# Transformer block: S5, pooling, attention and convolution branches, cross-attention, MLP

A Trainium2 kernel in Tile, and a series of changes to it. Each change is traced through the code, then its result is given.

The kernel keeps 512 tokens as the free dimension of `[P, L]` tiles and runs each projection as TensorE matmuls over 128-row slices, with operands split into high and low F32R parts. Four branches (S5 scan, windowed pooling, causal attention, convolution) feed `w_out`; cross-attention over a memory and a squared-ReLU MLP follow. `attn_pair` handles two heads per call, and the down projection runs 8 chunks of seven block products each, with sums kept in `acc` and the normalised rows written by `tail_out`. Buffers come from tagged pools, where the tiles of one tag share its slots. Tile derives the waits between engines and the hand-over of slots from the reads and writes of each tile.

## The inputs

The reference program's inputs, by name, type and shape:

~~~text
x: float32 [1, 512, 2048]
mem: float32 [1, 256, 2048]
rel_bias: float32 [32, 8]
mem_norm_g: float32 [2048]
norm_mix_g: float32 [1, 2048]
w_in: float32 [1, 2048, 3584]
s5_lam_re: float32 [1, 32, 64]
s5_lam_im: float32 [1, 32, 64]
s5_log_dt: float32 [1, 32]
s5_b_re: float32 [1, 32, 64, 16]
s5_b_im: float32 [1, 32, 64, 16]
s5_c_re: float32 [1, 32, 16, 64]
s5_c_im: float32 [1, 32, 16, 64]
s5_d: float32 [1, 512]
s5_w_glu: float32 [1, 512, 512]
pool_w: float32 [1, 4, 128, 128]
pool_scale: float32 [1, 512]
conv_w_dw: float32 [1, 31, 512]
conv_b_dw: float32 [1, 512]
conv_ln_g: float32 [1, 512]
conv_ln_b: float32 [1, 512]
conv_w_pw: float32 [1, 512, 512]
grp_norm_g: float32 [1, 2048]
w_out: float32 [1, 2048, 2048]
norm_x_g: float32 [1, 2048]
w_xq: float32 [1, 2048, 512]
w_xk: float32 [1, 2048, 512]
w_xv: float32 [1, 2048, 512]
w_xo: float32 [1, 512, 2048]
norm_mlp_g: float32 [1, 2048]
w_up: float32 [1, 2048, 8192]
w_down: float32 [1, 8192, 2048]
norm_final_g: float32 [2048]
~~~

## The kernel

This version passes the check below. Parts that the changes do not touch are left out, as marked.

~~~python
import math
from contextlib import ExitStack
import numpy as np
import concourse.bass as bass
import concourse.tile as tile
from concourse import mybir
from concourse._compat import with_exitstack
from concourse.masks import make_identity
F32 = mybir.dt.float32
F32R = mybir.dt.float32r
I32 = mybir.dt.int32
AF = mybir.ActivationFunctionType
OP = mybir.AluOpType
AX = mybir.AxisListType
PSUM = bass.MemoryType.PSUM
DRAM = bass.MemoryType.DRAM
P = 128
L = 512
D = 2048
KT = D // P
GW = 512
NG = 4
EPS = 1e-6
NEG = -1e30
HEADS = 8
MEM = 256
XH = 4
DFF = 8192
FC = 8
TAPS = 31
WINS = (2, 4, 8, 16)
PAD = 32
VEC = {}
# ... lines 34 to 39 left out
NVEC = _n
SIN_C = [(-1.0) ** k * math.pi ** (2 * k + 1) / math.factorial(2 * k + 1) for k in range(8)]
COS_C = [(-1.0) ** k * math.pi ** (2 * k) / math.factorial(2 * k) for k in range(9)]
EXP_C = [1.0 / math.factorial(k) for k in range(9)]
TWO_PI = 6.283185
# ... lines 45 to 48 left out
def trunk(ctx, tc, A, out):
    nc = tc.nc
    V, S, T, G, Q = nc.vector, nc.scalar, nc.tensor, nc.gpsimd, nc.sync
    URGENT = 100000
    def urgent():
        return tc.high_priority(offset=URGENT)
    def pool(name, bufs=1, **kw):
        return ctx.enter_context(tc.tile_pool(name=name, bufs=bufs, **kw))
    cp = pool("consts")
    wa = ExitStack()
    wp = wa.enter_context(tc.tile_pool(name="weights", bufs=1))
    ap = wa.enter_context(tc.tile_pool(name="acts", bufs=1))
    ps = pool("psum", space=PSUM)
    dr = pool("dram", space=DRAM)
    vec = cp.tile([P, NVEC], F32, name="vec")
    with tc.high_priority(offset=2 * URGENT):
        Q.dma_start(vec, A["vec"])
    def vc(key, i=0, n=1):
        o = VEC[key] + i
        return vec[:, o:o + n]
    ident = cp.tile([P, P], F32, name="ident")
    make_identity(nc, ident)
    ones = cp.tile([P, P], F32, name="ones")
    G.memset(ones, 1.0)
    cols = cp.tile([P, 4], F32, name="cols")
# ... lines 74 to 78 left out
    def psum_mm():
        t = ps.tile([P, L], F32, name="mm", bufs=3)
        return t
    def psum_two():
        return [ps.tile([P, L], F32, name="two", bufs=2) for _ in range(2)]
    def psum_acc():
        t = ps.tile([P, L], F32, name="acc", bufs=1)
        return t
    def psum_sm():
        t = ps.tile([P, L], F32, name="sm", bufs=2)
        return t
    def wload(w, kk):
        n = len(kk) * P
        with urgent():
            wr = wp.tile([P, 1024], F32, name="wr", bufs=2)
# ... lines 94 to 101 left out
            wh = wp.tile([P, 1024], F32R, name="wh", bufs=3)
            wl = wp.tile([P, 1024], F32R, name="wl", bufs=3)
# ... lines 104 to 107 left out
    def mm3(o, wh, wl, xh, xl, start, stop):
        T.matmul(o, wh, xh, start=start, stop=False)
        T.matmul(o, wh, xl, start=False, stop=False)
        T.matmul(o, wl, xh, start=False, stop=stop)
    def gemm(o, w, ks, xh, xl, first=True, last=True, unit=8, pre=None):
        for u in range(0, len(ks), unit):
            kk = ks[u:u + unit]
            h, l = pre if pre and u == 0 else wload(w, kk)
            for i, k in enumerate(kk):
                mm3(o, h[:, i * P:(i + 1) * P], l[:, i * P:(i + 1) * P], xh[k], xl[k],
                    first and u + i == 0, last and u + i == len(ks) - 1)
    def split(src, hname, lname, p, shape, bufs=None):
        kw = {} if bufs is None else {"bufs": bufs}
        h = p.tile(shape, F32R, name=hname, **kw)
        l = p.tile(shape, F32R, name=lname, **kw)
        S.activation(h, src, AF.Copy)
        V.tensor_tensor(l, src, h.bitcast(F32), op=OP.subtract)
        return h, l
    def split_g(src, h, l, g):
        S.activation(h, src, AF.Copy, scale=g)
        V.scalar_tensor_tensor(l, src, g, h.bitcast(F32), op0=OP.mult, op1=OP.subtract)
    def rsqrt(dst, src, scale, eps):
        n = src.shape[1]
        v = cp.tile([P, 4], F32, name="rq_v", bufs=2)
        b = cp.tile([P, 4], I32, name="rq_b", bufs=2)
        t = cp.tile([P, 4], F32, name="rq_t", bufs=2)
        y = cp.tile([P, 4], F32, name="rq_y", bufs=2)
# ... lines 135 to 144 left out
    def row_bcast(cols, o, n=L):
        for b in range(n // P):
            T.transpose(o[:, b * P:(b + 1) * P], cols[:, b:b + 1].to_broadcast([P, P]), ident)
    def col_sums(sq, alloc):
        c = alloc()
        for b in range(4):
            T.matmul(c[:, b:b + 1], sq[:, b * P:(b + 1) * P], ones[:, 0:1], start=True, stop=True)
        return c[:, :4]
    def sumsq(tiles):
        acc = cp.tile([P, L], F32, name="sqa", bufs=2)
        for i, t in enumerate(tiles):
            if i == 0:
                S.activation(acc, t, AF.Square)
            else:
                sq = cp.tile([P, L], F32, name="sqt")
                S.activation(sq, t, AF.Square)
                V.tensor_tensor(acc, acc, sq, op=OP.add)
        return acc
    def rs_cols(sq, scale, eps, post=None, alloc=psum_sm):
        c = col_sums(sq, alloc)
        rs = cp.tile([P, 4], F32, name="rs4", bufs=2)
        rsqrt(rs, c, scale, eps)
        if post is not None:
            V.tensor_scalar(rs, rs, post, None, op0=OP.mult)
        return rs
    def rs_psum(sq, scale, eps, post=None, alloc=psum_sm):
        rs = rs_cols(sq, scale, eps, post, alloc)
        o = alloc()
        row_bcast(rs, o)
        return o
    lc = ExitStack()
    pl = lc.enter_context(tc.tile_pool(name="conv", bufs=1, side="left", reuse_waits="tile"))
    rc = ExitStack()
    pa = rc.enter_context(tc.tile_pool(name="s5", bufs=1, side="right", reuse_waits="tile"))
    raw_n = [0]
    def raw():
        n = ("sA", "sA", "sB", "ss", "ss")[raw_n[0] % 5]
        raw_n[0] += 1
        t = pa.tile([P, 1024], F32, name=n, bufs=1 if n == "sB" else 2)
        return t
    sp_n = [0]
    scr = pa.tile([P, 1024], F32, name="scr")
    def sp():
        sp_n[0] += 1
        return scr[:, 16 * sp_n[0] - 16:16 * sp_n[0]]
    def poly(x, coef):
        acc = sp()
        V.tensor_scalar(acc, x, coef[-1], None, op0=OP.mult)
        for c in coef[-2:0:-1]:
            V.scalar_tensor_tensor(acc, acc, c, x, op0=OP.add, op1=OP.mult)
        V.tensor_scalar(acc, acc, coef[0], None, op0=OP.add)
        return acc
# ... lines 197 to 209 left out
    with tc.high_priority(offset=50000):
# ... lines 211 to 214 left out
        mag = pa.tile([P, 16], F32, name="mag")
# ... lines 216 to 223 left out
        thi = pa.tile([P, 16], F32R, name="thi")
# ... lines 225 to 251 left out
        craw = pa.tile([P, 16, 2, 16], F32, name="t1")
        Q.dma_start(craw, A["s5_c"])
        cpr = pa.tile([P, 16, 2, 16], F32, name="cpr")
        ctmp = pa.tile([P, 16, 16], F32, name="cs", bufs=2)
# ... lines 256 to 261 left out
        V.tensor_tensor(ctmp, craw[:, :, 1], frb, op=OP.mult)
        V.scalar_tensor_tensor(cpr[:, :, 1], cpr[:, :, 1], -1.0, ctmp, op0=OP.mult, op1=OP.subtract)
        cbuf = []
        for j in range(4):
            cb = pa.tile([P, 2, P], F32, name=f"cb{j}")
            G.memset(cb, 0.0)
            cbuf.append(cb)
        rot = []
        for n, step, nm in ((16, 32, "rot_a"), (32, 1, "rot_b")):
            it = pa.tile([P, 32], F32, name="it")
            G.iota(it[:, :n], pattern=[[step, n]], base=0, channel_multiplier=0, allow_small_or_imprecise_dtypes=True)
            f = pa.tile([P, 16, n], F32, name=nm)
            k = pa.tile([P, 16, 32], I32, name="t1")
            q = pa.tile([P, 16, 32], F32, name="t2")
# ... lines 276 to 279 left out
            V.tensor_copy(k, f)
            V.tensor_tensor(f, f, k, op=OP.subtract)
            V.tensor_tensor(f, f, q, op=OP.add)
            V.tensor_copy(k, f)
            V.tensor_tensor(f, f, k, op=OP.subtract)
            rot.append(f)
    XH_ = [None] * KT
    XL_ = [None] * KT
    def act_tiles(k):
        h = ap.tile([P, L], F32R, name=f"ah{k}")
        l = ap.tile([P, L], F32R, name=f"al{k}")
        return h, l
    rsx = cp.tile([P, L], F32, name="rsx")
    w_first = wload(A["w_in"][0], list(range(8)))
    with urgent():
# ... lines 295 to 300 left out
        sx = cp.tile([P, 8], F32, name="sx")
# ... lines 302 to 305 left out
        ssx = cp.tile([P, 4], F32, name="ssx")
        V.reduce_sum(ssx, sx.rearrange("p (a b) -> p a b", b=2), axis=AX.X)
        rx4 = cp.tile([P, 4], F32, name="rx4")
        rsqrt(rx4, ssx, 1.0 / D, EPS)
        pb = psum_sm()
        row_bcast(rx4, pb)
        S.activation(rsx, pb, AF.Copy)
    def proj(ct, o=None):
        if o is None:
            o = psum_mm()
        gemm(o, A["w_in"][ct], list(range(KT)), XH_, XL_, pre=w_first if ct == 0 else None)
        return o
    yn_d = {}
    YH, YL = [None] * KT, [None] * KT
    def norm_sums(tiles, pre=1.0, alloc=psum_sm):
        return rs_cols(sumsq(tiles), pre * pre / GW, EPS, None if pre == 1.0 else pre, alloc)
    def norm_apply(g, tiles, rs, spill=False, alloc=psum_sm):
        o = alloc()
        row_bcast(rs, o)
        for i, t in enumerate(tiles):
            k = 4 * g + i
            V.tensor_tensor(t, t, o, op=OP.mult)
            if spill:
                d = dr.tile([P, L], F32, name=f"yn{k}")
                G.dma_start(d, t)
                yn_d[k] = d
            else:
                YH[k], YL[k] = act_tiles(k)
                split_g(t, YH[k], YL[k], vc("grp_g", k))
    ya = [None] * 4
    us5 = {}
    def s5_in(c):
        o = proj(c, psum_acc() if c == 0 else None)
        with urgent():
            u = pa.tile([P, L], F32, name="s5u", bufs=2)
            V.tensor_tensor(u, o, rsx, op=OP.mult)
            us5[c] = u
            us5[c, 0], us5[c, 1] = split(u, "s5uh", "s5ul", pa, [P, L])
    st = {}
    b4d = []
    with urgent():
        b4, b4h, b4l = raw(), raw(), raw()
        Q.dma_start(b4, A["s5_b"])
        b4h = b4h.bitcast(F32R)
        S.activation(b4h, b4, AF.Copy)
        V.tensor_tensor(b4l.bitcast(F32R), b4, b4h.bitcast(F32), op=OP.subtract)
        for i, t in enumerate((b4h.bitcast(F32), b4l)):
            d = dr.tile([P, 1024], F32, name=f"b4d{i}")
            G.dma_start(d, t)
            b4d.append(d)
    def s5_load(s):
        b96 = pa.tile([96, 2 * P], F32R, name="b96", bufs=2)
        u96 = pa.tile([96, L], F32R, name="u96", bufs=2)
        sl = slice(32 * (s % 4), 32 * (s % 4) + 32)
        for i in range(3):
            d = slice(32 * i, 32 * i + 32)
            Q.dma_start(b96.bitcast(F32)[d], b4d[i % 2][sl, 256 * (s // 4):256 * (s // 4) + 256])
            Q.dma_start(u96.bitcast(F32)[d], us5[s // 4, i // 2].bitcast(F32)[sl])
        bu = psum_two()
        for r in range(2):
            T.matmul(bu[r], b96[:, r * P:(r + 1) * P], u96, start=True, stop=True)
        st[s, "bu"] = bu
    def s5_trig(s):
        fr = pa.tile([P, L], F32, name="t1")
        g2 = pa.tile([P, L], F32, name="t2")
# ... lines 371 to 374 left out
        ss = pa.tile([P, 2, L], F32, name="ss", bufs=2)
# ... lines 376 to 379 left out
        cs = pa.tile([P, L], F32, name="cs", bufs=2)
        S.activation(cs, fr, AF.Sin, bias=m_half_pi, scale=TWO_PI)
        st[s, "ss"], st[s, "cs"] = ss, cs
    def s5_in_rot(s):
        ss, bu = st[s, "ss"], st[s, "bu"]
        b = pa.tile([P, 2, L], F32, name="sB")
        for r in range(2):
            V.tensor_tensor(b[:, r], bu[r], ss[:, 1 - r], op=OP.mult)
        st[s, "b"] = b
    def s5_scan(s):
        ss, cs, bu, b = (st[s, k] for k in ("ss", "cs", "bu", "b"))
        a = pa.tile([P, 2, L], F32, name="sA", bufs=2)
# ... lines 392 to 407 left out
    def s5_out(s):
# ... lines 409 to 414 left out
        for hf in range(2):
            sl = slice(64 * hf, 64 * hf + 64)
            o = cb[sl, :, 32 * j + 16 * hf:32 * j + 16 * hf + 16]
            S.activation(o, cpr[sl, s], AF.Copy)
        for r in range(2):
            T.matmul(yps, cb[:, r], a[:, r], start=j == 0 and r == 0, stop=j == 3 and r == 1)
        if j == 3:
            c = s // 4
            y = pl.tile([P, L], F32, name=f"ya{c}")
            V.scalar_tensor_tensor(y, us5[c], vc("s5_d", c), yps, op0=OP.mult, op1=OP.add)
            ya[c] = y
    def s5_gelu(c):
        y = ya[c]
        S.activation(y, y, AF.Gelu_apprx_tanh)
    def s5_glu():
        gh, gl = [], []
        for c in range(0, 4, 2):
            h = pa.tile([P, 2, L], F32R, name="sA", bufs=2)
            l = pa.tile([P, 2, L], F32R, name="ss", bufs=2)
            for i in range(2):
                S.activation(h[:, i], ya[c + i], AF.Copy)
                V.tensor_tensor(l[:, i], ya[c + i], h[:, i].bitcast(F32), op=OP.subtract)
                gh.append(h[:, i])
                gl.append(l[:, i])
        for c in range(4):
            o = psum_mm()
            gemm(o, A["s5_w_glu"][c], list(range(4)), gh, gl)
            t = pa.tile([P, L], F32, name="t1" if c % 2 else "t2")
            S.activation(t, o, AF.Tanh, scale=0.5)
            V.scalar_tensor_tensor(ya[c], t, 1.0, ya[c], op0=OP.add, op1=OP.mult)
        norm_apply(0, ya, norm_sums(ya, 0.5), True)
    wdw = cp.tile([P, 4 * TAPS], F32, name="wdw")
    V.tensor_scalar(wdw, vc("w_dw", 0, 4 * TAPS), 0.5, None, op0=OP.mult)
    hc = [None] * 4
    hps = {}
    def conv_in(c):
        o = proj(12 + c)
        with urgent():
            gt = pl.tile([P, L], F32, name="gt")
# ... lines 454 to 456 left out
        with urgent():
            vt = pl.tile([P, L], F32, name="vt")
            V.tensor_tensor(vt, o, rsx, op=OP.mult)
            hp = pl.tile([P, L + PAD], F32, name="pad", bufs=4)
# ... lines 461 to 463 left out
    def conv_dw(cs):
        for c in cs:
            hc[c] = pl.tile([P, L], F32, name=f"hc{c}")
        for j in range(TAPS):
            o = PAD - TAPS + 1 + j
            for c in cs:
                w = wdw[:, c * TAPS + j:c * TAPS + j + 1]
                if j == 0:
                    V.tensor_scalar(hc[c], hps[c][:, o:o + L], w, vc("b_dw", c), op0=OP.mult, op1=OP.add)
                else:
                    V.scalar_tensor_tensor(hc[c], hps[c][:, o:o + L], w, hc[c], op0=OP.mult, op1=OP.add)
    sh_, sl_ = [], []
    def conv_ln():
        s = cp.tile([P, L], F32, name="sqa", bufs=2)
# ... lines 478 to 480 left out
        m = psum_mm()
        T.matmul(m, ones, s, start=True, stop=True)
        for c in range(4):
            V.scalar_tensor_tensor(hc[c], m, -1.0 / GW, hc[c], op0=OP.mult, op1=OP.add)
        o = rs_psum(sumsq(hc), 1.0 / GW, EPS, alloc=psum_mm)
        for c in range(4):
# ... lines 487 to 489 left out
            h, l = act_tiles(12 + c)
            S.activation(h, t, AF.Copy)
            V.tensor_tensor(l, t, h.bitcast(F32), op=OP.subtract)
            sh_.append(h)
            sl_.append(l)
    yc = []
    def conv_out():
        for c in range(4):
            o = psum_mm()
            gemm(o, A["conv_w_pw"][c], list(range(4)), sh_, sl_)
            t = pl.tile([P, L], F32, name=f"hc{c}")
            S.activation(t, o, AF.Copy)
            yc.append(t)
    yb = []
    def pool_group(g):
        w = WINS[g]
        o = proj(4 + g)
        with urgent():
            u = pl.tile([P, L + PAD], F32, name="pad", bufs=4)
# ... lines 509 to 511 left out
        while sh < w:
            nxt = pl.tile([P, L + PAD], F32, name="vt" if k % 2 else "gt")
# ... lines 514 to 519 left out
        V.tensor_tensor(cur[:, PAD:PAD + 16], cur[:, PAD:PAD + 16], vc("corr", 16 * g, 16), op=OP.mult)
        V.scalar_tensor_tensor(cur[:, PAD:], cur[:, PAD:], 1.0 / w, u[:, PAD:], op0=OP.mult, op1=OP.subtract)
        h, l = split(cur[:, PAD:], "pad", "pad", pl, [P, L], bufs=4)
        o2 = psum_sm()
        mm3(o2, wph[:, g], wpl[:, g], h, l, True, True)
        y = pl.tile([P, L], F32, name=f"hc{g}")
        S.activation(y, o2, AF.Copy, scale=vc("pool_s", g))
        yb.append(y)
    def pool_weights():
        wpr = raw()
        Q.dma_start(wpr[:, :L], A["pool_w"])
        h = cp.tile([P, 4, P], F32R, name="wph")
        l = cp.tile([P, 4, P], F32R, name="wpl")
        r = wpr[:, :L].rearrange("p (g m) -> p g m", g=4)
        S.activation(h, r, AF.Copy)
        V.tensor_tensor(l, r, h.bitcast(F32), op=OP.subtract)
        return h, l
    wph, wpl = pool_weights()
    qkv_d = {}
    def qkv(ct):
        o = proj(16 + ct)
        with urgent():
            t = pl.tile([P, L], F32, name="ev")
            if ct < 4:
                V.scalar_tensor_tensor(t, o, -0.125, rsx, op0=OP.mult, op1=OP.mult)
            else:
                V.tensor_tensor(t, o, rsx, op=OP.mult)
            d = dr.tile([P, L], F32, name=f"qkv{ct}")
            G.dma_start(d, t)
        qkv_d[ct] = d
    relp = pa.tile([P, 8], F32, name="relp")
    Q.dma_start(relp, A["rel_bias"])
    oh = pa.tile([P, 640], F32, name="ss", bufs=2)
    Q.dma_start(oh, A["onehot"])
    lgn = pa.tile([8, 640], F32, name="scr")
    Q.dma_start(lgn, A["logn"])
    rb = psum_two()
    for c0, c1 in ((0, 512), (512, 640)):
        T.matmul(rb[c0 // 512][:8, :c1 - c0], relp, oh[:, c0:c1], start=True, stop=True)
    rv = pa.tile([8, 640], F32, name="sB")
    V.scalar_tensor_tensor(rv[:, :512], rb[0][:8], -1.0, lgn[:, :512], op0=OP.mult, op1=OP.subtract)
    V.scalar_tensor_tensor(rv[:, 512:], rb[1][:8, :128], -1.0, lgn[:, 512:], op0=OP.mult, op1=OP.subtract)
    rvd = dr.tile([8, 640], F32, name="rvd")
    Q.dma_start(rvd, rv)
    skew = dr.tile([8, P, 640], F32, name="skew")
    for h in range(8):
        Q.dma_start(skew[h], rvd[h:h + 1].to_broadcast([P, 640]))
    rsm = cp.tile([P, MEM], F32, name="rsm")
    def mem_norm():
        sm = cp.tile([P, 8], F32, name="sm_")
        for i in range(8):
            t = pl.tile([P, L], F32, name="gt" if i % 2 else "vt")
            Q.dma_start(t, A["memtok"][i // 4, :, (i % 4) * L:(i % 4 + 1) * L])
            S.activation(t, t, AF.Square, accum_out=sm[:, i:i + 1])
        ssm = cp.tile([P, 2], F32, name="ssm")
        V.reduce_sum(ssm, sm.rearrange("p (a b) -> p a b", b=4), axis=AX.X)
        rm2 = cp.tile([P, 2], F32, name="rm2")
        rsqrt(rm2, ssm, 1.0 / D, EPS)
        pm = psum_sm()
        row_bcast(rm2, pm, MEM)
        S.activation(rsm, pm[:, :MEM], AF.Copy)
    s5_in(0)
    for g in range(4):
        pool_group(g)
    norm_apply(1, yb, norm_sums(yb), True)
    mem_norm()
    s5_in(1)
# ... lines 587 to 594 left out
    with tc.manual_schedule(engines={mybir.EngineType.DVE}):
        with tc.high_priority(offset=50000):
# ... lines 597 to 600 left out
            for s in range(16):
# ... lines 602 to 604 left out
                if s < 15:
                    s5_in_rot(s + 1)
                if s % 4 == 0 and s:
                    s5_gelu(s // 4 - 1)
                s5_out(s)
# ... lines 610 to 618 left out
    hp_ = hx.enter_context(tc.tile_pool(name="h", bufs=1, side="right", reuse_waits="tile"))
    hres = []
    for c in range(KT):
        t = hp_.tile([P, L], F32, name=f"h{c}")
        Q.dma_start(t, A["xT"][:, c])
        hres.append(t)
    def y_load(k):
        t = pl.tile([P, L], F32, name=("gt", "vt")[k % 2])
        (G if k < 4 else Q).dma_start(t, yn_d[k])
        YH[k], YL[k] = act_tiles(k)
        split_g(t, YH[k], YL[k], vc("grp_g", k))
    def wout(ks, cs=range(KT)):
        for c in cs:
            o = psum_mm()
            gemm(o, A["w_out"][c], ks, YH, YL)
            with urgent():
                V.tensor_tensor(hres[c], o, hres[c], op=OP.add)
    with tc.high_priority(offset=50000):
        for i in range(4, 8):
            y_load(i)
    sb = ExitStack()
    pb_ = sb.enter_context(tc.tile_pool(name="attn", bufs=1, side="left", reuse_waits="tile"))
    yd = []
    def attn_pair(c):
        vt = pb_.tile([P, L], F32, name="vraw")
        Q.dma_start(vt, qkv_d[8 + c])
        vp = psum_sm()
        for b in range(4):
            T.transpose(vp[:, b * P:(b + 1) * P], vt[:, b * P:(b + 1) * P], ident)
        v = pb_.tile([P, L], F32, name="v", bufs=2)
        S.activation(v, vp, AF.Copy)
        k = ap.tile([P, L], F32, name=f"ah{8 + c % 2}")
        Q.dma_start(k, qkv_d[4 + c])
        q = ap.tile([P, L], F32, name=f"ah{10 + c % 2}")
        Q.dma_start(q, qkv_d[c])
        y = pl.tile([P, L], F32, name=f"ya{c}")
        yd.append(y)
        hs = [slice(64 * hd, 64 * hd + 64) for hd in range(2)]
        tb, mx, dn, pr = [], [], [], {}
        for hd in range(2):
            t = pb_.tile([P, L], F32, name="tb", bufs=2)
            Q.dma_start(t, bass.AP(tensor=skew.tensor, offset=skew.offset + (2 * c + hd) * P * 640 + 127,
                                   ap=[[639, P], [1, L]]))
            tb.append(t)
            mx.append(pb_.tile([P, 4], F32, name="mx", bufs=2))
            dn.append(pb_.tile([P, 4], F32, name="dn", bufs=2))
        for grp in ((0, 1), (2,), (3,)):
            sc = psum_two()
            outs = {}
            for a in grp:
                n = P * (a + 1)
                for hd in range(2):
                    o = sc[hd][:, P:n + P] if a == 1 else sc[hd][:, :n]
                    T.matmul(o, q[hs[hd], a * P:(a + 1) * P], k[hs[hd], :n], start=True, stop=True)
                    outs[a, hd] = o
            for hd in range(2):
                for a in grp:
                    n = P * (a + 1)
                    p = pb_.tile([P, n], F32, name=f"p{a}", bufs=2)
                    V.tensor_tensor_reduce(p, outs[a, hd], tb[hd][:, L - n:], 1.0, -NEG, op0=OP.add, op1=OP.min,
                                           accum_out=mx[hd][:, a:a + 1])
                    pr[hd, a] = p
            for hd in range(2):
                for a in grp:
                    S.activation(pr[hd, a], pr[hd, a], AF.Exp, bias=mx[hd][:, a:a + 1], scale=-1.0,
                                 accum_out=dn[hd][:, a:a + 1])
            for hd in range(2):
                for a in grp:
                    V.reciprocal(dn[hd][:, a:a + 1], dn[hd][:, a:a + 1])
                    S.activation(pr[hd, a], pr[hd, a], AF.Copy, scale=dn[hd][:, a:a + 1])
        o = psum_acc()
        for kb in range(4):
            n = P * (4 - kb)
            ph = []
            for hd in range(2):
                pt = psum_sm()
                for a in range(kb, 4):
                    T.transpose(pt[:, (a - kb) * P:(a - kb + 1) * P], pr[hd, a][:, kb * P:(kb + 1) * P], ident)
                t = pb_.tile([P, L], F32, name="pt", bufs=3)
                S.activation(t[:, :n], pt[:, :n], AF.Copy)
                ph.append(t)
            for hd in range(2):
                T.matmul(o[hs[hd], kb * P:], v[:, kb * P + 64 * hd:kb * P + 64 * hd + 64], ph[hd][:, :n],
                         start=kb == 0, stop=kb == 3)
        S.activation(y, o, AF.Copy)
    with tc.high_priority(offset=50000):
        for c in range(4):
            attn_pair(c)
    wout(list(range(4, 8)))
    with tc.high_priority(offset=50000):
        for i in range(4):
            y_load(i)
    wout(list(range(4)), range(10))
# ... lines 712 to 718 left out
    pc = sc_.enter_context(tc.tile_pool(name="stage_c", bufs=1, side="right", reuse_waits="tile"))
    raw_s = ExitStack()
    pr_ = raw_s.enter_context(tc.tile_pool(name="mem_raw", bufs=1, side="left", reuse_waits="tile"))
    mh, ml = [], []
    with tc.high_priority(offset=20000):
        for k in range(0, KT, 4):
            wr = pr_.tile([P, 1024], F32, name="raw", bufs=3)
            Q.dma_start(wr, A["memT"][:, k:k + 4].rearrange("p k n -> p (k n)"))
            for i in range(0, 4, 2):
                h, l = act_tiles((k + i) // 2)
                for j in range(2):
                    sl = slice(j * MEM, (j + 1) * MEM)
                    split_g(wr[:, (i + j) * MEM:(i + j + 1) * MEM], h[:, sl], l[:, sl], vc("mem_g", k + i + j))
                    mh.append(h[:, sl])
                    ml.append(l[:, sl])
    KH, KL, VH, VL = [], [], [], []
    def mem_k(c):
        o = psum_mm()
        gemm(o[:, :MEM], A["w_xk"][c], list(range(KT)), mh, ml)
        t = pc.tile([P, MEM], F32, name="kvt", bufs=2)
        V.tensor_tensor(t, o[:, :MEM], rsm, op=OP.mult)
        h, l = split(t, f"kh{c}", f"kl{c}", pc, [P, MEM])
        KH.append(h)
        KL.append(l)
    def mem_v(c):
        o = psum_mm()
        gemm(o[:, :MEM], A["w_xv"][c], list(range(KT)), mh, ml)
        t = pc.tile([P, MEM], F32, name="kvt", bufs=2)
        V.tensor_tensor(t, o[:, :MEM], rsm, op=OP.mult)
        vp = psum_sm()
        for b in range(2):
            T.transpose(vp[:, b * P:(b + 1) * P], t[:, b * P:(b + 1) * P], ident)
        h, l = split(vp[:, :MEM], f"vh{c}", f"vl{c}", pc, [P, MEM])
        VH.append(h)
        VL.append(l)
    mem_k(0)
    rs_c = norm_sums(yc)
# ... lines 756 to 769 left out
    pq = sc_.enter_context(tc.tile_pool(name="stage_q", bufs=1, side="left", reuse_waits="tile"))
    def h_split(g):
        for k in range(KT):
            XH_[k], XL_[k] = act_tiles(k)
            split_g(hres[k], XH_[k], XL_[k], vc(g, k))
    rsh = cp.tile([P, L], F32, name="rsx")
    with urgent():
        h_split("x_g")
        o = rs_psum(sumsq(hres), 1.0 / D, EPS)
        S.activation(rsh, o, AF.Copy)
    OH, OL = [], []
    for c in range(XH):
        o = psum_mm()
        gemm(o, A["w_xq"][c], list(range(KT)), XH_, XL_)
        qf = pq.tile([P, L], F32, name="qf")
# ... lines 785 to 788 left out
        for a in range(4):
            mm3(sc4[a], qh[:, a * P:(a + 1) * P], ql[:, a * P:(a + 1) * P], KH[c], KL[c], True, True)
        mx = pq.tile([P, 4], F32, name="mx", bufs=2)
        dn = pq.tile([P, 4], F32, name="dn", bufs=2)
# ... lines 793 to 795 left out
        pr = pq.tile([P, 4, MEM], F32, name="pr", bufs=2)
# ... lines 797 to 803 left out
        for m in range(2):
            pt = psum_sm()
            for a in range(4):
                T.transpose(pt[:, a * P:(a + 1) * P], pr[:, a, m * P:(m + 1) * P], ident)
            ph, pl = split(pt, "pth", "ptl", pq, [P, L], bufs=2)
            mm3(po, VH[c][:, m * P:(m + 1) * P], VL[c][:, m * P:(m + 1) * P], ph, pl, m == 0, m == 1)
        oh_, ol_ = split(po, f"oh{c}", f"ol{c}", pq, [P, L])
        OH.append(oh_)
        OL.append(ol_)
    for c in range(KT):
        o = psum_mm()
# ... lines 815 to 817 left out
    with urgent():
        h_split("mlp_g")
        o = rs_psum(sumsq(hres), 1.0 / D, EPS)
        rsh2 = cp.tile([P, L], F32, name="rsx")
        S.activation(rsh2, o, AF.Copy)
    sc_.close()
    zc = ExitStack()
    pz = zc.enter_context(tc.tile_pool(name="up", bufs=1, side="left", reuse_waits="tile"))
    xd = {(i, b): dr.tile([P, 1024], F32, name=f"xd{i}{b}") for i in (2, 3, 4, 7) for b in range(2)}
    def h_block(b, dn, j):
        o = psum_sm()
        for i in range(4):
            T.transpose(o[:, i * P:(i + 1) * P], hres[8 * dn + 4 * j + i][:, b * P:(b + 1) * P], ident)
        return o
    for j in range(2):
        sl = slice(j * L, (j + 1) * L)
        for b in range(2):
            xs = pz.tile([P, 8, 256], F32, name="z", bufs=2).rearrange("p a n -> p (a n)")
            x2, x3, x4, x7 = (xs[:, i * L:(i + 1) * L] for i in range(4))
            S.activation(x2, h_block(b, 0, j), AF.Copy)
            S.activation(x3, h_block(b, 1, j), AF.Copy, scale=-1.0)
            S.activation(x7, h_block(b + 2, 1, j), AF.Copy)
            V.tensor_tensor(x4, x7, h_block(b + 2, 0, j), op=OP.subtract)
            for i, x in ((2, x2), (3, x3), (4, x4), (7, x7)):
                Q.dma_start(xd[i, b][:, sl], x)
    hx.close()
    p2a = pool("down_a", side="right", reuse_waits="tile")
    ud = {}
    def up_pair(q, pr):
        z = pz.tile([P, 8, 256], F32, name="z", bufs=2)
        for i in range(2):
            o = psum_mm()
            gemm(o, A["w_up"][8 * q + 2 * pr + i], list(range(KT)), XH_, XL_)
            with urgent():
                r = pz.tile([P, L], F32, name="r", bufs=2)
                V.scalar_tensor_tensor(r, o, 0.0, rsh2, op0=OP.max, op1=OP.mult)
                S.activation(z[:, 1:3] if i else z[:, 0:8:7], r.rearrange("p (a b) -> p a b", a=2), AF.Square)
        with urgent():
            V.tensor_tensor(z[:, 3], z[:, 7], z[:, 2], op=OP.add)
            V.tensor_tensor(z[:, 4], z[:, 3], z[:, 0], op=OP.subtract)
            V.tensor_tensor(z[:, 5], z[:, 0], z[:, 7], op=OP.subtract)
            V.tensor_tensor(z[:, 6], z[:, 4], z[:, 1], op=OP.subtract)
            h, l = split(z[:, :7], "zh", "zl", pz, [P, 7, 256])
            for i, t in enumerate((h, l)):
                if pr == 0:
                    ud[q, i] = dr.tile([P, 7, 4, 256], F32, name=f"ud{q}{i}")
                G.dma_start(ud[q, i][:, :, pr], t.bitcast(F32))
    NC_ = DFF // P // FC
# ... lines 866 to 869 left out
    wa.close()
    p2 = pool("down", side="left", reuse_waits="tile")
    acc, first = {}, {}
    def slot(p, name, shape, dt):
        if name in first:
            return first.pop(name)
        return p.tile(shape, dt, name=name)
    def hold(name, shape, dt):
        first[name] = p2.tile(shape, dt, name=name)
    ACC, RAW, UT, WT = [P, 2, 2, L], [P, 4, L], [P, 4, 256], [P, 2, L]
# ... lines 880 to 884 left out
    for n in range(1, 3):
        hold(f"u{n}0", UT, F32R)
        hold(f"u{n}1", UT, F32R)
    for n in range(4, 8):
        hold(f"wq{n}", RAW, F32)
    def acc_tile(i, eng=G):
        t = slot(p2, f"x{i}", ACC, F32)
        if (i, 0) in xd:
            for b in range(2):
                eng.dma_start(t[:, b].rearrange("p j n -> p (j n)"), xd[i, b])
        acc[i] = t
    def flat(t):
        return t.rearrange("p a n -> p (a n)")
    raws, us, ws = [0], [0], [0]
    def raw2():
        n = raws[0] % 8
        raws[0] += 1
        return slot(p2a if n < 4 else p2, f"wq{n}", RAW, F32)
    def u_load(q, idx):
        n = us[0] % 3
        us[0] += 1
        uu = []
        for i in range(2):
            t = slot(p2 if n else p2a, f"u{n}{i}", UT, F32R)
            Q.dma_start(t.bitcast(F32), ud[q, i][:, idx])
            uu.append(t)
        return uu
    def w_tiles():
        n = ws[0] % 5
        ws[0] += 1
        return [slot(p2 if n > 1 else p2a, f"w2{c}{n}", WT, F32R) for c in "hl"]
    sets = [True]
    def down_product(q, idx, w, comb, acc_to, last=None):
        with urgent():
            uu = u_load(q, idx)
            wt = {}
            for j in range(2):
                for a in range(2):
                    r = [x[j][:, 2 * a:2 * a + 2] for x in (w,) + tuple(t for c in comb for t in c)]
                    for c in range(0, len(r) - 1, 3):
                        V.tensor_tensor(flat(r[c + 1]), flat(r[c + 2]), flat(r[c + 3]), op=OP.subtract)
                    h, l = w_tiles()
                    S.activation(flat(h), flat(r[0]), AF.Copy)
                    V.tensor_tensor(flat(l), flat(r[0]), flat(h).bitcast(F32), op=OP.subtract)
                    wt[j, a] = h, l
        o = psum_two() + [psum_sm(), psum_sm()] if sets[0] else [psum_mm(), psum_mm(), psum_mm(), psum_acc()]
        sets[0] = not sets[0]
        def part(j, a, b):
            h, l = wt[j, a]
            for p in range(2):
                uh, ul = (t[:, 2 * a + p, b * P:(b + 1) * P] for t in uu)
                T.matmul(o[2 * j + b], uh, h[:, p], start=a == 0 and p == 0, stop=False)
                T.matmul(o[2 * j + b], uh, l[:, p], start=False, stop=False)
                T.matmul(o[2 * j + b], ul, h[:, p], start=False, stop=a == 1 and p == 1)
        def evict(j, b):
            with urgent():
                for i in acc_to:
                    x = acc[abs(i)][:, b, j]
                    if q == 0 and (i, 0) not in xd:
                        S.activation(x, o[2 * j + b], AF.Copy)
                    else:
                        V.tensor_tensor(x, x, o[2 * j + b], op=OP.add if i > 0 else OP.subtract)
        if last:
            for b in range(2):
                for j in range(2):
                    part(j, 0, b)
                    part(j, 1, b)
                    evict(j, b)
                last(b)
        else:
            for j in range(2):
                for a in range(2):
                    for b in range(2):
                        part(j, a, b)
                for b in range(2):
                    evict(j, b)
    def merge(o, a, b, op):
        for h in range(2):
            x, y, z = (flat(acc[i][:, h]) for i in (o, a, b))
            V.tensor_tensor(x, y, z, op=op)
    def down_chunk(q):
        last = q == NC_ - 1
        with urgent():
            b22, b11, b12, b21 = [], [], [], []
            for b, i, k in ((b22, 1, 1), (b11, 0, 0), (b12, 0, 1), (b21, 1, 0)):
                for j in range(2):
                    t = raw2()
                    Q.dma_start(t, A["w_down"][q, i, k, :, j])
                    b.append(t)
        if q == 0:
            acc_tile(3, Q)
            acc_tile(1)
            acc_tile(6)
        down_product(q, 6, b22, (), (-3,) if last else (3,))
        if q == 0:
            for i in (7, 4, 5, 2):
                acc_tile(i)
        if q == NC_ - 3:
            merge(2, 2, 1, OP.add)
            merge(6, 6, 1, OP.add)
        down_product(q, 0, b11, (), (2, 6) if q >= NC_ - 3 else (1,))
        down_product(q, 4, b22, ((b12, b12, b11), (b22, b22, b12)), (6,))
        down_product(q, 5, b11, ((b11, b22, b11),), (7,))
        if last:
            merge(3, 3, 6, OP.add)
            merge(7, 7, 6, OP.add)
            merge(4, 7, 4, OP.subtract)
            down_product(q, 3, b12, (), (3, 7))
            tail_sums(1, 1, 7)
            tail_sums(0, 1, 3)
            down_product(q, 2, b22, ((b22, b22, b21),), (-4,))
            tail_sums(1, 0, 4)
            tail_rs(slice(2, 4))
            down_product(q, 1, b21, (), (2,), tail)
        else:
            down_product(q, 2, b22, ((b22, b22, b21),), (4,))
            down_product(q, 3, b12, (), (5,))
            if q == NC_ - 2:
                merge(7, 7, 5, OP.add)
                merge(4, 4, 5, OP.add)
                merge(3, 5, 3, OP.subtract)
            down_product(q, 1, b21, (), (2,))
    ssq = cp.tile([P, 4, 4], F32, name="sx")
    rf = cp.tile([P, 4], F32, name="rf")
    ss1 = cp.tile([P, 4], F32, name="ss1")
    G.memset(ssq.rearrange("p a b -> p (a b)"), 0.0)
    fin = {}
    def tail_sums(t, i, a):
        if not fin:
            fin["g"] = flat(raw2())
            Q.dma_start(fin["g"], A["fin_row"].to_broadcast([P, D]))
            fin["sq"] = flat(raw2())
        with urgent():
            for b in range(2):
                S.activation(fin["sq"][:, :1024], flat(acc[a][:, b]), AF.Square,
                             accum_out=ssq[:, 2 * t + b, i:i + 1])
    def tail_rs(sl):
        with urgent():
            V.reduce_sum(ss1[:, sl], ssq[:, sl], axis=AX.X)
            rsqrt(rf[:, sl], ss1[:, sl], 1.0 / D, EPS)
    def tail_out(t, b, i, a):
        x = flat(acc[a][:, b])
        V.scalar_tensor_tensor(x, x, rf[:, 2 * t + b:2 * t + b + 1], fin["g"][:, 1024 * i:1024 * i + 1024],
                               op0=OP.mult, op1=OP.mult)
        r0 = 256 * t + P * b
        Q.dma_start(out[r0:r0 + P, 1024 * i:1024 * i + 1024], x)
    def tail(b):
        with urgent():
            for j in range(2):
                S.activation(fin["sq"][:, 1024:1024 + L], acc[2][:, b, j], AF.Square,
                             accum_out=ssq[:, b, 2 * j:2 * j + 1])
            tail_rs(slice(b, b + 1))
            tail_out(0, b, 0, 2)
            tail_out(0, b, 1, 3)
        tail_out(1, b, 1, 7)
        tail_out(1, b, 0, 4)
    for q in range(NC_):
        down_chunk(q)
def _bucket(dist):
    n = np.maximum(dist, 0)
    large = 16 + (np.log(np.maximum(n, 1) / 16) / np.log(2048 / 16) * 16).astype(np.int64)
    return np.where(n < 16, n, np.minimum(large, 31)).astype(np.int32)
def _shape_consts():
    d = 511 - np.arange(640)
    onehot = np.zeros((P, 640), np.float32)
    ok = d >= 0
    onehot[_bucket(d[ok]), np.arange(640)[ok]] = 1.0
    n = (ok & (d <= 128)).astype(np.int64) + (ok & (d % 4 == 0)) + (ok & (d % 16 == 0))
    logn = np.where(n > 0, np.log(np.maximum(n, 1)), NEG).astype(np.float32)
    corr = np.ones((4, 16), np.float32)
    for g, w in enumerate(WINS):
        t = np.arange(16)
        corr[g] = w / np.minimum(t + 1, w)
    return onehot, np.broadcast_to(logn, (8, 640)), corr
# ... lines 1059 to 1063 left out
    def col(v):
        return np.asarray(v).reshape(-1, P).T
    def wt(w):
        w = np.asarray(w)
        k, m = w.shape
        return w.reshape(k // P, P, m // P, P).transpose(2, 1, 0, 3)
    def states(v):
        return np.asarray(v).reshape(16, P).T
# ... lines 1072 to 1100 left out
def kernel(**inputs):
# ... lines 1102 to 1106 left out
    A = {k[3:]: nc.dram_tensor(k, a.shape, mybir.dt.from_np(a.dtype), kind="ExternalInput").ap()
         for k, a in arrays.items()}
    out = nc.dram_tensor("out", (L, D), F32, kind="ExternalOutput").ap()
    with _tile.TileContext(nc, schedule_with_timeline_sim=True) as tc:
        trunk(tc, A, out)
    r = _run(nc, [arrays], core_ids=[0])
# ... lines 1113 to 1115 left out
~~~

## The check

Each version is built for the chip and then run in the instruction-level simulator with its race detector on. The run must end, and the outputs must be finite and agree with the reference within bounds. A version can fail by a data race (a PSUM bank conflict among them), a semaphore race, a deadlock, NaN or inf, wrong values, a read of memory that it has not written, or a refusal by the build. The simulator fills memory that was never written with NaN and refuses most reads of bytes that still belong to an earlier tile. Tile gives a tile its slot at its first write; tiles of one tag take their slots in the order in which the code first writes them, while other ready work may be reordered; a deadlock over slots is found when the kernel is built.

## Change 1, to the kernel above

~~~diff
--- before.py
+++ after.py
@@ -639,21 +639,33 @@
     sb = ExitStack()
     pb_ = sb.enter_context(tc.tile_pool(name="attn", bufs=1, side="left", reuse_waits="tile"))
     yd = []
+    vzs = []
+    for i in range(4):
+        vz = pb_.tile([P, 4, P], F32, name=f"v{i}")
+        G.memset(vz, 0.0)
+        vzs.append(vz)
     def attn_pair(c):
         vt = pb_.tile([P, L], F32, name="vraw")
         Q.dma_start(vt, qkv_d[8 + c])
         vp = psum_sm()
         for b in range(4):
             T.transpose(vp[:, b * P:(b + 1) * P], vt[:, b * P:(b + 1) * P], ident)
-        v = pb_.tile([P, L], F32, name="v", bufs=2)
-        S.activation(v, vp, AF.Copy)
+        v = []
+        for hd in range(2):
+            vz = vzs[2 * (c % 2) + hd]
+            S.activation(vz[:, :, 64 * hd:64 * hd + 64], vp.rearrange("p (b m) -> p b m", b=4)[:, :, 64 * hd:64 * hd + 64],
+                         AF.Copy)
+            v.append(vz)
         k = ap.tile([P, L], F32, name=f"ah{8 + c % 2}")
         Q.dma_start(k, qkv_d[4 + c])
-        q = ap.tile([P, L], F32, name=f"ah{10 + c % 2}")
-        Q.dma_start(q, qkv_d[c])
+        q = []
+        for hd in range(2):
+            qz = ap.tile([P, L], F32, name=f"a{'hl'[hd]}{10 + c % 2}")
+            G.memset(qz[64 - 64 * hd:128 - 64 * hd], 0.0)
+            Q.dma_start(qz[64 * hd:64 * hd + 64], qkv_d[c][64 * hd:64 * hd + 64])
+            q.append(qz)
         y = pl.tile([P, L], F32, name=f"ya{c}")
         yd.append(y)
-        hs = [slice(64 * hd, 64 * hd + 64) for hd in range(2)]
         tb, mx, dn, pr = [], [], [], {}
         for hd in range(2):
             t = pb_.tile([P, L], F32, name="tb", bufs=2)
@@ -669,7 +681,7 @@
                 n = P * (a + 1)
                 for hd in range(2):
                     o = sc[hd][:, P:n + P] if a == 1 else sc[hd][:, :n]
-                    T.matmul(o, q[hs[hd], a * P:(a + 1) * P], k[hs[hd], :n], start=True, stop=True)
+                    T.matmul(o, q[hd][:, a * P:(a + 1) * P], k[:, :n], start=True, stop=True)
                     outs[a, hd] = o
             for hd in range(2):
                 for a in grp:
@@ -698,8 +710,7 @@
                 S.activation(t[:, :n], pt[:, :n], AF.Copy)
                 ph.append(t)
             for hd in range(2):
-                T.matmul(o[hs[hd], kb * P:], v[:, kb * P + 64 * hd:kb * P + 64 * hd + 64], ph[hd][:, :n],
-                         start=kb == 0, stop=kb == 3)
+                T.matmul(o[:, kb * P:], v[hd][:, kb], ph[hd][:, :n], start=kb == 0 and hd == 0, stop=kb == 3 and hd == 1)
         S.activation(y, o, AF.Copy)
     with tc.high_priority(offset=50000):
         for c in range(4):
@@ -899,13 +910,13 @@
     def raw2():
         n = raws[0] % 8
         raws[0] += 1
-        return slot(p2a if n < 4 else p2, f"wq{n}", RAW, F32)
+        return (p2a if n < 4 else p2).tile([P, 4, L], F32, name=f"wq{n}")
     def u_load(q, idx):
         n = us[0] % 3
         us[0] += 1
         uu = []
         for i in range(2):
-            t = slot(p2 if n else p2a, f"u{n}{i}", UT, F32R)
+            t = (p2 if n else p2a).tile([P, 4, 256], F32R, name=f"u{n}{i}")
             Q.dma_start(t.bitcast(F32), ud[q, i][:, idx])
             uu.append(t)
         return uu
~~~

The change gives each attention head zero-padded `qz` and `vz` operands for full-partition matmuls and makes `raw2` and `u_load` allocate tiles directly instead of through `slot`. Two things are to be checked: whether the other head's half of every `qz` and `vz` is zero when a matmul reads it, and whether tiles tagged `wq4` to `wq7` and `u10` to `u21` obtain slots while their `hold` tiles stay in `first`.

`G.memset(vz, 0.0)` fills each of `v0` to `v3` whole. The index `vzs[2 * (c % 2) + hd]` gives tiles 0 and 2 only to `hd` 0 and tiles 1 and 3 only to `hd` 1, and the activation writes only columns `64 * hd:64 * hd + 64` of each block. The other 64 columns therefore stay zero through all four pairs. Each `qz` is a new tile: for `hd` 0 the memset covers partitions 64 to 127 and the DMA 0 to 63, for `hd` 1 the reverse, so all 128 are written. In `o`, `start` is true only at `kb` 0, `hd` 0, over all 512 columns; the other seven matmuls accumulate and add zero to the other head's rows.

The `hold` calls for `wq4` to `wq7` and `u10` to `u21` contain no write. A tile takes its slot at its first write, so an entry left in `first` owns none. For these tags `raw2` and `u_load` return tiles that `Q.dma_start` fills, and `[P, 4, L]` and `[P, 4, 256]` equal `RAW` and `UT`. The first one loaded in chunk 0 is the first of its tag to claim the slot.

Verdict: it passes the check.

Result: the version passed the check.

## Change 2, to the kernel above

~~~diff
--- before.py
+++ after.py
@@ -950,7 +950,6 @@
                     part(j, 0, b)
                     part(j, 1, b)
                     evict(j, b)
-                last(b)
         else:
             for j in range(2):
                 for a in range(2):
@@ -958,6 +957,7 @@
                         part(j, a, b)
                 for b in range(2):
                     evict(j, b)
+    sets = [True]
     def merge(o, a, b, op):
         for h in range(2):
             x, y, z = (flat(acc[i][:, h]) for i in (o, a, b))
~~~

The change removes the `last(b)` call from `down_product` and assigns `sets = [True]` once more after that function. Two things are to be checked: whether `down_product` sees one consistent `sets` value, so that its PSUM tiles alternate as before, and whether every row and column of `out` is still written in the last chunk.

`down_product` reads `sets` from `trunk` when it runs. Both assignments store `[True]`, and both execute before `for q in range(NC_):` makes the first call. That call takes `psum_two() + [psum_sm(), psum_sm()]` and flips the flag; the next takes three `psum_mm()` and one `psum_acc()`. No flip has happened when the second assignment runs, so the alternation holds over all 8 × 7 = 56 calls.

`tail` reaches `down_product` through one call, `down_product(q, 1, b21, (), (2,), tail)`. With `last(b)` gone, the parameter only selects the branch at `if last:`. `tail` is what calls `tail_out`, and `tail_out` holds the store `Q.dma_start(out[r0:r0 + P, 1024 * i:1024 * i + 1024], x)`. Two calls of `tail`, with four `tail_out` each, make up eight blocks of 128 × 1024, which is 1048576 elements, the whole 512 × 2048 output.

None of those eight stores is issued now. The sums in `acc` are finished but never leave SBUF, and the DRAM tensor keeps the NaN that the simulator puts in unwritten memory.

Verdict: it produces NaN or inf.

Result: the version produced NaN or inf.

~~~text
output 0 (1, 512, 2048): relative error nan (under 2e-2 is asked for); farthest at (0, 0, 0): nan for -5.97540807723999; 1048576 of 1048576 elements are not finite
~~~

## Change 3, on top of change 1

~~~diff
--- before.py
+++ after.py
@@ -910,13 +910,13 @@
     def raw2():
         n = raws[0] % 8
         raws[0] += 1
-        return (p2a if n < 4 else p2).tile([P, 4, L], F32, name=f"wq{n}")
+        return slot(p2a if n < 4 else p2, f"wq{n}", RAW, F32)
     def u_load(q, idx):
         n = us[0] % 3
         us[0] += 1
         uu = []
         for i in range(2):
-            t = (p2 if n else p2a).tile([P, 4, 256], F32R, name=f"u{n}{i}")
+            t = slot(p2 if n else p2a, f"u{n}{i}", UT, F32R)
             Q.dma_start(t.bitcast(F32), ud[q, i][:, idx])
             uu.append(t)
         return uu
~~~

The change makes `raw2` and `u_load` take their tiles through `slot` again, so the tiles made by `hold` are used first. Two things are to be checked: whether each held tile in `first` is popped and written before any later tile of its tag, and whether `RAW` and `UT` give the shapes and types that the loads and their readers expect.

`hold` puts `wq4` to `wq7` and `u10`, `u11`, `u20`, `u21` into `first` before any chunk runs. Each `down_chunk` calls `raw2` eight times for weights, so chunk 0 goes through `n` 0 to 7 and `first.pop(name)` returns the four held `wq` tiles at `n` 4 to 7. `u_load` counts modulo 3: the second product pops `u10` and `u11`, the third `u20` and `u21`. Each popped tile is the target of a `Q.dma_start` straight after. Later calls no longer find the name and go to `p.tile`, so the held tile is the first written of its tag.

`RAW` is `[P, 4, L]` in F32. `down_product` reads it as `x[j][:, 2 * a:2 * a + 2]`, two of four rows of 512, which matches `WT`, and `flat` of it has 2048 columns, the width of `fin["g"]`. `UT` is `[P, 4, 256]` in F32R. The load views it as F32 to match `ud[q, i][:, idx]`, and `part` indexes rows 0 to 3 and two column blocks of 128. Every access lies inside its tile.

Verdict: it passes the check.

Result: the version passed the check.

## Change 4, to the kernel above

~~~diff
--- before.py
+++ after.py
@@ -899,13 +899,13 @@
     def raw2():
         n = raws[0] % 8
         raws[0] += 1
-        return slot(p2a if n < 4 else p2, f"wq{n}", RAW, F32)
+        return (p2a if n < 4 else p2).tile([P, 4, L], F32, name=f"wq{n}")
     def u_load(q, idx):
         n = us[0] % 3
         us[0] += 1
         uu = []
         for i in range(2):
-            t = slot(p2 if n else p2a, f"u{n}{i}", UT, F32R)
+            t = (p2 if n else p2a).tile([P, 4, 256], F32R, name=f"u{n}{i}")
             Q.dma_start(t.bitcast(F32), ud[q, i][:, idx])
             uu.append(t)
         return uu
~~~

The change makes `raw2` and `u_load` allocate a new tile on every call instead of first taking the tile that `hold` stored in `first`. Two things are to be checked: whether held tiles of `wq4` to `wq7` and `u10` to `u21` that are never written leave their slots free for the new tiles, and whether the spelled-out shapes match `RAW` and `UT` for every tag.

The printed `hold` calls make `wq4` to `wq7` and `u10`, `u11`, `u20`, `u21` with `p2.tile` and store them in `first`. `hold` issues no write, and `raw2` and `u_load`, which now bypass `slot`, no longer pop these entries. Tile gives a slot at the first write, so these eight tiles never own one. For each of those tags the first tile written is the first one loaded in chunk 0, by `Q.dma_start(t, A["w_down"][q, i, k, :, j])` for the weights or by the load in `u_load`. With eight weight tiles per chunk, `wq4` then comes round once a chunk, and its next tile takes the slot after the readers of the earlier one.

`RAW` is `[P, 4, L]` and `UT` is `[P, 4, 256]`, the very shapes now spelled out, with F32 and F32R unchanged. That is 8192 and 4096 bytes per partition for every tag. The pool choice, `p2a` for `n < 4` or for `n` 0 and `p2` otherwise, is also the same expression. Loads, the `flat` views and the slices in `part` see identical tiles.

Verdict: it passes the check.

Result: the version passed the check.

## Change 5, on top of change 3

~~~diff
--- before.py
+++ after.py
@@ -652,7 +652,9 @@
             T.transpose(vp[:, b * P:(b + 1) * P], vt[:, b * P:(b + 1) * P], ident)
         v = []
         for hd in range(2):
-            vz = vzs[2 * (c % 2) + hd]
+            vz = pb_.tile([P, 4, P], F32, name=f"v{hd}")
+            if c == 0:
+                G.memset(vz[:, :, 64 - 64 * hd:128 - 64 * hd], 0.0)
             S.activation(vz[:, :, 64 * hd:64 * hd + 64], vp.rearrange("p (b m) -> p b m", b=4)[:, :, 64 * hd:64 * hd + 64],
                          AF.Copy)
             v.append(vz)
~~~

The change allocates `vz` inside `attn_pair` under the tags `v0` and `v1`, clearing its other half only when `c == 0`, while the `vzs` tiles stay. Two things are to be checked: whether the slots of `v0` and `v1` pass from the `vzs` tiles to the new ones, and whether the other head's half of `vz` holds zeros belonging to that tile in every pair.

`pb_` has `bufs=1`, so `v0` and `v1` have one slot each. The `vzs` tiles are still written by `G.memset(vz, 0.0)`, but no matmul reads them now, so pair 0's tiles can take the slots after those memsets. In pair 0 the new memset writes the other head's 64 columns of each block and the activation writes the remaining 64. All 512 columns belong to the new tile.

For `c` 1, `pb_.tile` makes another `v0`, which takes the slot once the four matmuls of pair 0 that read the earlier one are done. `if c == 0:` is false, so only the activation writes it: columns 0 to 63 of each of four blocks, 256 of 512. At `kb` 0, `hd` 0, `T.matmul(o[:, kb * P:], v[hd][:, kb], ...)` reads all 128 columns of block 0. Columns 64 to 127 still belong to pair 0's `v0`, and the simulator refuses the read. `v1` has the same gap, but its matmul into `o` follows. On a chip the slot would still hold pair 0's zeros, so only the ownership rule is broken.

Verdict: it reads memory that it has not written, or goes out of bounds.

Result: the version read memory that it had not written, or went out of bounds.

~~~text
RuntimeError: Attempt to read data for sbuf tensor v0_3598 (id: 577) accessed memory that's potentially conflicting with
  - v0_3460 (line 655, id: 548)
~~~

## Change 6, on top of change 3

~~~diff
--- before.py
+++ after.py
@@ -639,11 +639,6 @@
     sb = ExitStack()
     pb_ = sb.enter_context(tc.tile_pool(name="attn", bufs=1, side="left", reuse_waits="tile"))
     yd = []
-    vzs = []
-    for i in range(4):
-        vz = pb_.tile([P, 4, P], F32, name=f"v{i}")
-        G.memset(vz, 0.0)
-        vzs.append(vz)
     def attn_pair(c):
         vt = pb_.tile([P, L], F32, name="vraw")
         Q.dma_start(vt, qkv_d[8 + c])
@@ -652,7 +647,9 @@
             T.transpose(vp[:, b * P:(b + 1) * P], vt[:, b * P:(b + 1) * P], ident)
         v = []
         for hd in range(2):
-            vz = vzs[2 * (c % 2) + hd]
+            vz = pb_.tile([P, 4, P], F32, name=f"v{hd}")
+            if c == 0:
+                G.memset(vz[:, :, 64 - 64 * hd:128 - 64 * hd], 0.0)
             S.activation(vz[:, :, 64 * hd:64 * hd + 64], vp.rearrange("p (b m) -> p b m", b=4)[:, :, 64 * hd:64 * hd + 64],
                          AF.Copy)
             v.append(vz)
~~~

The change removes `vzs` and allocates `vz` inside `attn_pair` under the tags `v0` and `v1`, clearing the other head's half only when `c == 0`. Two things are to be checked: whether every column of `vz` read by the matmuls into `o` has been written in that tile for each `c`, and whether each new `vz` waits for the previous pair's matmuls before taking the slot.

In pair 0, `G.memset(vz[:, :, 64 - 64 * hd:128 - 64 * hd], 0.0)` and the activation together write all 128 columns of each of the four blocks. For `c` 1, 2 and 3 the condition `if c == 0:` is false, yet `pb_.tile([P, 4, P], F32, name=f"v{hd}")` still makes a new tile. Its only writer is the activation, which for `hd` 0 covers columns 0 to 63 of each block, 256 of 512. The first matmul of pair 1 that reads `v`, at `kb` 0 and `hd` 0, takes `v[hd][:, kb]`, all 128 columns of block 0. Columns 64 to 127 were never written in this `v0`.

`pb_` has `bufs=1`, so tag `v0` has one slot. Pair 1's activation, the first write of its tile, waits until the four matmuls reading pair 0's `v0` have released it. That wait is sound, but it hands over a slot whose unwritten bytes still belong to pair 0's tile, and the simulator refuses the read of them. A chip would find the zeros that pair 0 left there, so only the simulator's rule is broken.

Verdict: it reads memory that it has not written, or goes out of bounds.

Result: the version read memory that it had not written, or went out of bounds.

~~~text
RuntimeError: Attempt to read data for sbuf tensor v0_3590 (id: 573) accessed memory that's potentially conflicting with
  - v0_3452 (line 650, id: 544)
~~~
